# A change to a kernel

A Trainium2 kernel in raw Bass. Each change is traced through the code before it is run; then its result is given, and at the end why.

## The inputs

From the reference program:

~~~python
D_MODEL = 1024
BATCH = 1
SEQ = 512
DEPTH = 1
CHUNK = 64
D_MIX = D_MODEL
D_SSM = D_MIX // 2
SSM_GROUP = 16
N_SSM_GROUPS = D_SSM // SSM_GROUP
SSM_STATE = 64
D_CONV = D_MIX - D_SSM
CONV_WIDTH = 31
D_IN_PROJ = D_SSM + 2 * D_CONV
PEER_HEADS = 8
PEER_KEYS = 128
PEER_EXPERTS = PEER_KEYS * PEER_KEYS
PEER_TOPK = 16
PEER_DKEY = 256
PEER_HALF = PEER_DKEY // 2
PEER_BLOCK = 128
EPS = 1e-6
DT_MIN = 0.001
DT_MAX = 0.1
kernel_name = "hybrid_s5_conformer_peer_block"
~~~

The reference program's inputs, by name, type and shape:

~~~text
x: float32 [1, 512, 1024]
norm1_g: float32 [1, 1024]
w_in: float32 [1, 1024, 1536]
lam_re: float32 [1, 32, 64]
lam_im: float32 [1, 32, 64]
log_dt: float32 [1, 32]
ssm_b_re: float32 [1, 32, 64, 16]
ssm_b_im: float32 [1, 32, 64, 16]
ssm_c_re: float32 [1, 32, 16, 64]
ssm_c_im: float32 [1, 32, 16, 64]
ssm_d: float32 [1, 512]
glu_w: float32 [1, 32, 16, 16]
glu_b: float32 [1, 512]
conv_w: float32 [1, 31, 512]
conv_b: float32 [1, 512]
conv_ln_g: float32 [1, 512]
conv_ln_b: float32 [1, 512]
w_out: float32 [1, 1024, 1024]
norm2_g: float32 [1, 1024]
peer_wq: float32 [1, 1024, 2048]
peer_k1: float32 [1, 128, 128]
peer_k2: float32 [1, 128, 128]
peer_u: float32 [1, 16384, 1024]
peer_v: float32 [1, 16384, 1024]
final_g: float32 [1024]
~~~

## The kernel

This version passes the check below. Parts that the changes do not touch are left out, as marked.

~~~python
from contextlib import ExitStack
import numpy as np
import concourse.bass as bass
from concourse import mybir
F32 = mybir.dt.float32
F32R = mybir.dt.float32r
F16 = mybir.dt.float16
U32 = mybir.dt.uint32
ALU = mybir.AluOpType
ACT = mybir.ActivationFunctionType
AX_X = mybir.AxisListType.X
P = 128
D = 1024
T = 512
NC = D // P
GROUPS, CH, STATE = 32, 16, 64
PAIRS = GROUPS // 2
SUB = P // CH
NSUB = T // SUB
# ... lines 20 to 25 stand in the diff
EPS = 1e-6
WIN, WOUT, WQ = 0, 12, 20
UT = WQ + 2 * HEADS
VT = UT + KEYS
NTILES = VT + KEYS
ALONE = 32
STEP_TOK = 8
SPREAD = T // STEP_TOK
# ... lines 34 to 37 left out
GSCALE = 16384.0
EXP_AT = 18
V_G1, V_G2, V_GF, V_CB, V_LG, V_LB, V_D, V_GB, V_CW = 0, 8, 16, 24, 28, 32, 36, 40, 44
NV = V_CW + CT * WIDTH
S_LR, S_LI, S_DT, S_BR, S_BI, S_CR, S_CI = 0, 16, 32, 48, 304, 560, 816
NS = 1072
NEG = -3.0e38
TWO_PI = (6.28125, 0.0019350051879882812, 3.019916050e-07)
MAGIC = 12582912.0
PI_IN = 3.1415925
def wait(eng, sem, value):
    if not (isinstance(value, int) and value <= 0):
        eng.wait_ge(sem, value)
class Chain:
    def __init__(self, eng, sem):
        self.eng, self.sem, self.n = eng, sem, 0
    def step(self, ins):
        ins.then_inc(self.sem, 1)
        self.n += 1
        self.eng.wait_ge(self.sem, self.n)
def build(nc, vecs, ssm, xT, glu_bd, keys, tiles, outT):
    with ExitStack() as ctx:
        def sb(name, shape, dt=F32, c=ctx):
            return c.enter_context(nc.sbuf_tensor(name, shape, dt))
        def sem(name):
            return ctx.enter_context(nc.semaphore(name))
        vec = sb("vec", [P, NV])
        ones = sb("ones", [P, P])
        ident = sb("ident", [P, P])
        iota_row = sb("iota_row", [P, P])
        iota16 = sb("iota16", [P, TOPK])
        epsc = sb("epsc", [P, 1])
        rstd = sb("rstd", [P, T])
# ... lines 71 to 73 left out
        raw = sb("raw", [P, 2, D])
        w_hi = sb("w_hi", [P, 2, D], F32R)
        w_lo = sb("w_lo", [P, 2, D], F32R)
        keyT = sb("keyT", [P, 2, KEYS])
        PS = ctx.enter_context(nc.psum_tensor("PS", [P, 8, T], F32))
        u_scr = nc.dram_tensor("u_scr", [SUB, CH, GROUPS, NSUB], F32).ap()
        y_scr = nc.dram_tensor("y_scr", [GROUPS, CH, SUB, NSUB], F32).ap()
        act_scr = nc.dram_tensor("act_scr", [KEYS, P, T], F32).ap()
        gate_scr = nc.dram_tensor("gate_scr", [P, T // GCH, KEYS * GCH], F32).ap()
        pre = ExitStack()
        prm = sb("prm", [P, NS], F32, pre)
        bd = sb("bd", [P, CT, P], F32, pre)
        xuc = sb("xuc", [P, NC, T], F32, pre)
# ... lines 87 to 93 stand in the diff
        small = sb("small", [P, 12, PAIRS], F32, pre)
        cp_r = sb("cp_r", [P, PAIRS, SUB + 1, CH], F32, pre)
        cp_i = sb("cp_i", [P, PAIRS, SUB + 1, CH], F32, pre)
        m1 = sb("m1", [P, 2, PAIRS, P], F32, pre)
# ... lines 98 to 103 stand in the diff
        m2 = x2[:].rearrange("p c t -> p (c t)").rearrange("p (g m) -> p g m", g=GROUPS)
        tmp = big[:, 0:PAIRS * (SUB + 1) * CH]
        kimp = big[:, 0:4096].rearrange("p (g m) -> p g m", g=GROUPS)
        za, zb, zc, zt = (big[:, i * 1024:(i + 1) * 1024] for i in range(4))
        ysb = big[:, 0:2048]
        sq = big[:, 4096:8192].rearrange("p (c t) -> p c t", c=NC)
        ab_r = big[:, 4096:6144].rearrange("p (a j h) -> p a j h", a=PAIRS, j=SUB)
        ab_i = big[:, 6144:8192].rearrange("p (a j h) -> p a j h", a=PAIRS, j=SUB)
        u_sub = big[:, 4096:6144].rearrange("p (g c) -> p g c", g=GROUPS)
# ... lines 113 to 150 left out
        route.close()
        gst = sb("gst", [P, 2, KEYS, GCH], F32, peer)
        peer.close()
        late = ExitStack()
        g_in = sb("g_in", [P, 2, T // GCH, 2, GCH], F32, late)
        a_in = sb("a_in", [P, 2, 2, T], F32, late)
        wt = sb("wt", [P, 2, T], F32, late)
        wt_hi = sb("wt_hi", [P, 2, T], F32R, late)
# ... lines 159 to 166 stand in the diff
        mm_done = [sem(f"mm_done{s}") for s in range(2)]
        evacuated = [sem(f"evacuated{s}") for s in range(2)]
# ... lines 169 to 186 stand in the diff
        s_done, s_out, top_done, key_done, sub_done, exp_done, sel_done, selT_done, selT_out, wt_part = map(sem, (
            "s_done", "s_out", "top_done", "key_done", "sub_done", "exp_done", "sel_done", "selT_done", "selT_out",
            "wt_part"))
        oh_done = [sem(f"oh_done{s}") for s in range(OH)]
        g_mm = [sem(f"g_mm{s}") for s in range(OH)]
        g_out = [sem(f"g_out{s}") for s in range(OH)]
        g_stored = [sem(f"g_stored{s}") for s in range(2)]
        ga_in = [sem(f"ga_in{s}") for s in range(2)]
        wt_done = [sem(f"wt_done{s}") for s in range(2)]
        peer_done, fin_done, fsq_done, fms_done, fstd_done, out_ready, out_stored = map(sem, (
            "peer_done", "fin_done", "fsq_done", "fms_done", "fstd_done", "out_ready", "out_stored"))
        block = ctx.enter_context(nc.Block())
        TURN_TILES = SPREAD // TB
        TILE_GROUPS = STEP_TOK // GROUP
        SLOT_USES = P // GROUP // OH
        R_WOUT, R_WQ, R_U, R_V = WOUT // 2, WQ // 2, UT // 2, VT // 2
        R_SPREAD = R_U + ALONE // 2
        R_REST = R_SPREAD + SPREAD // 2
        @block.sync
        def _(sp):
            def load(r, s):
                wait(sp, lo_done[s], r)
# ... lines 209 to 219 stand in the diff
            for r in range(1, 4):
                load(r, 0)
                load(r, 1)
# ... lines 223 to 236 stand in the diff
            sp.wait_ge(k_out, 8)
            for j in range(SUB):
                n = (SUB - j) * CH
                sp.dma_start(m2[j * CH:(j + 1) * CH, :, j * CH:P], kimp[0:CH, :, 0:n]).then_inc(m2_in, 16)
            sp.wait_ge(y_out, 4)
            for i in range(SUB):
                for e in range(2):
                    sp.dma_start(y_scr.rearrange("(a e) h i c -> e i h a c", e=2)[e, i],
                                 ysb[i * CH:(i + 1) * CH, e * 1024:(e + 1) * 1024].rearrange("h (a c) -> h a c", a=PAIRS)
                                 ).then_inc(y_stored, 16)
            sp.dma_start(x2[:], xT).then_inc(x_again, 16)
            sp.wait_ge(y_stored, 16 * SUB * 2)
            sp.dma_start(y_t, y_scr.rearrange("(a q) h i c -> (q h) a (i c)", a=CT)).then_inc(y_in, 16)
# ... lines 250 to 255 left out
            def u_step(r, j, s):
                load(r + 1, s)
                sp.wait_ge(evacuated[s], r + 1)
# ... lines 259 to 264 left out
            def store_piece(turn, half, k):
# ... lines 266 to 270 left out
                dst = gate_scr[:, chunk:chunk + 1] if isinstance(turn, int) else gate_scr[:, bass.ds(chunk, 1)]
# ... lines 272 to 320 left out
        def _(pool):
            def split_lo(r, s):
                pool.wait_ge(hi_done[s], r + 1)
                pool.tensor_tensor(w_lo[:, s, :], raw[:, s, :], w_hi[:, s, :].bitcast(F32), ALU.subtract
                                   ).then_inc(lo_done[s], 1)
            for s in range(2):
                pool.sem_inc(act_stored[s], 16)
                pool.sem_inc(g_stored[s], 16 * PIECES)
            for b in range(OH):
                pool.sem_inc(g_out[b], 1)
                pool.sem_inc(g_mm[b], 1)
            pool.sem_inc(s_out, 1)
            pool.sem_inc(selT_out, 1)
            pool.iota(tab["kk"][:], [[0, PAIRS], [1, SUB + 1]], base=0, channel_multiplier=0,
                      allow_small_or_imprecise_dtypes=True).then_inc(iota_ok, 1)
            pool.memset(ones[:], 1.0).then_inc(const_ok, 1)
            pool.memset(epsc[:], EPS).then_inc(const_ok, 1)
            pool.memset(ident[:], 0.0).then_inc(const_ok, 1)
            pool.wait_ge(const_ok, 3)
            pool.affine_select(out=ident[:], in_=ident[:], compare_op=ALU.not_equal, fill=1.0, base=0,
                               pattern=[[-1, P]], channel_multiplier=1).then_inc(const_ok, 1)
            pool.memset(hc[:, :, 0:PAD], 0.0).then_inc(const_ok, 1)
            pool.iota(iota_row[:], [[1, P]], base=0, channel_multiplier=0,
                      allow_small_or_imprecise_dtypes=True).then_inc(const_ok, 1)
# ... lines 345 to 351 stand in the diff
                split_lo(r, 0)
                split_lo(r, 1)
        @block.scalar
        def _(act):
            def split_hi(r, s):
# ... lines 357 to 393 stand in the diff
                               PS[:, 4 + k % 4, :], ACT.Copy).then_inc(m1_out, 1)
            for k in range(8):
                act.wait_ge(k_part, k + 1)
# ... lines 397 to 402 stand in the diff
            for a in range(CT):
                act.wait_ge(xc_done, a + 1)
                act.activation(hc[:, a, 0:T], cv[:, a, :], ACT.Square).then_inc(csq_done, 1)
            act.wait_ge(var_done, 1)
            act.activation(sg[:, 0, :], PS[:, 3, :], ACT.Sqrt, bias=epsc[:], scale=1.0 / T).then_inc(cstd_done, 1)
            for a in range(CT):
                act.wait_ge(ypre_done, a + 1)
                act.activation(y_t[:, a, :], y_t[:, a, :], ACT.Gelu).then_inc(gelu_done, 1)
            for a in range(CT):
                act.wait_ge(glu_done, a + 1)
                act.activation(ysb[:, a * T:(a + 1) * T], PS[:, 4 + a, :], ACT.Sigmoid,
                               bias=vec[:, V_GB + a:V_GB + a + 1]).then_inc(gsig_done, 1)
            for a in range(CT):
                act.wait_ge(hn_done, a + 1)
                act.activation(cv[:, a, :], cv[:, a, :], ACT.Silu, bias=vec[:, V_LB + a:V_LB + a + 1],
                               scale=vec[:, V_LG + a:V_LG + a + 1]).then_inc(silu_done, 1)
            for a in range(CT):
                act.wait_ge(silu_done, a + 1)
                act.activation(rhs_hi[:, CT + a, :], cv[:, a, :], ACT.Copy).then_inc(rhs_hi_done, 1)
# ... lines 422 to 458 left out
            with act.Fori(0, TB) as it:
                for q in range(TURN_TILES):
                    u_step(it * (TURN_TILES // 2) + (R_SPREAD + q // 2),
                           it * (TURN_TILES // 2) + (ALONE // 2 + q // 2), q % 2)
                    half, w = q // (TURN_TILES // 2), q % (TURN_TILES // 2)
                    if w == 0:
                        act.wait_ge(g_stored[half], it * (16 * PIECES) + 16 * PIECES)
                    for b in range(TILE_GROUPS):
                        t0, o = w * STEP_TOK + b * GROUP, (q % 2) * TILE_GROUPS + b
                        act.wait_ge(g_mm[o], it * SLOT_USES + (q // 2 + 2))
                        act.activation(gst[:, half, :, t0:t0 + GROUP].rearrange("p i t -> p t i"),
                                       PS[:, 2 + o, :].rearrange("p (t i) -> p t i", t=GROUP), ACT.Copy,
                                       scale=1.0 / GSCALE).then_inc(g_out[o], 1)
# ... lines 472 to 474 left out
            with act.Fori(0, KEYS // 2 - 1) as it:
                for s in range(2):
                    split_hi(it + (R_V + 1), s)
            for c in range(NC):
                act.wait_ge(fin_done, c + 1)
                act.activation(fsq[:, c, :], x2[:, c, :], ACT.Square).then_inc(fsq_done, 1)
            act.wait_ge(fms_done, 1)
# ... lines 482 to 506 stand in the diff
                pe.wait_ge(ab_done, 1)
                if k >= 4:
                    pe.wait_ge(m1_out, k - 3)
                for a in range(4):
                    src = (ab_r, ab_i)[k // 4][:, (k % 4) * 4 + a].rearrange("p j h -> p (j h)")
                    mm = pe.transpose(PS[:, 4 + k % 4, a * P:(a + 1) * P], src, ident[:])
                mm.then_inc(m1_part, 1)
            for k in range(8):
                pe.wait_ge(cp_done, 1)
                pe.wait_ge(m1_out if k < 4 else k_out, 5 + k if k < 4 else k - 3)
                for w in range(4):
                    a, rows = (k // 2) * 4 + w, slice((k % 2) * STATE, (k % 2 + 1) * STATE)
                    for ri, (b0, cp) in enumerate(((S_BR, cp_r), (S_BI, cp_i))):
                        mm = pe.matmul(PS[0:CH, 4 + k % 4, w * P:(w + 1) * P],
                                       prm[rows, b0 + a * CH:b0 + (a + 1) * CH],
                                       cp[rows, a, 0:SUB, :].rearrange("p k h -> p (k h)"),
                                       start=(ri == 0), stop=(ri == 1))
                mm.then_inc(k_part, 1)
            pe.wait_ge(u_in, 16)
            pe.wait_ge(k_out, 8)
            for ri in range(2):
                for g in range(GROUPS):
                    a, rows = g // 2, slice((g % 2) * STATE, (g % 2 + 1) * STATE)
# ... lines 530 to 535 stand in the diff
                a, rows = g // 2, slice((g % 2) * STATE, (g % 2 + 1) * STATE)
                out = PS[:, 4 + 2 * (g % 2) + a // 8, (a % 8) * NSUB:(a % 8 + 1) * NSUB]
                pe.matmul(out, m2[:, g, :], u_sub[:, g, :], start=True, stop=False)
                pe.matmul(out, cp_r[rows, a, 1:SUB + 1, :].rearrange("p k h -> p (k h)"),
                          sp_r[rows, a, 0:NSUB], start=False, stop=False)
                mm = pe.matmul(out, cp_i[rows, a, 1:SUB + 1, :].rearrange("p k h -> p (k h)"),
# ... lines 542 to 551 stand in the diff
            pe.wait_ge(bd_in, 16)
            pe.wait_ge(y_out, 4)
# ... lines 554 to 572 stand in the diff
                    for b in range(TB):
                        mm = pe.matmul(PS[:, 4 + s, b * P:(b + 1) * P], q_sb[:, s, b * P:(b + 1) * P],
                                       keyT[:, s, :], start=True, stop=True)
                    mm.then_inc(s_done, 1)
            with pe.Fori(0, ALONE // 2) as it:
                for s in range(2):
                    stream(it + R_U, s)
            with pe.Fori(0, TB) as it:
                pe.wait_ge(sel_done, it + 1)
                pe.wait_ge(selT_out, it * 2 + 1)
                for k in range(3):
                    mm = pe.transpose(PS[:, 6, k * P:(k + 1) * P], sel_now[:, k, :], ident[:])
                mm.then_inc(selT_done, 1)
                for q in range(TURN_TILES):
                    stream(it * (TURN_TILES // 2) + (R_SPREAD + q // 2), q % 2)
                    for b in range(TILE_GROUPS):
# ... lines 589 to 591 left out
                        for t in range(GROUP):
                            out = PS[:, 2 + o, t * P:(t + 1) * P]
                            pe.matmul(out, oh_1[:, o, t, :], oh_gh[:, o, t, :], start=True, stop=False)
                            mm = pe.matmul(out, oh_1[:, o, t, :], oh_gl[:, o, t, :], start=False, stop=True)
# ... lines 596 to 599 left out
            def v_step(r, k, s, first, last):
# ... lines 601 to 603 left out
                for m in range(NC):
                    hi, lo = w_hi[:, s, m * P:(m + 1) * P], w_lo[:, s, m * P:(m + 1) * P]
                    pe.matmul(PS[:, m, :], hi, wt_hi[:, s, :], start=first, stop=False, skip_group_check=True)
                    pe.matmul(PS[:, m, :], hi, wt_lo[:, s, :], start=False, stop=False, skip_group_check=True)
                    mm = pe.matmul(PS[:, m, :], lo, wt_hi[:, s, :], start=False, stop=last, skip_group_check=True)
                    if last:
                        mm.then_inc(peer_done, 1)
                if not last:
                    mm.then_inc(mm_done[s], 1)
            for s in range(2):
                pe.wait_ge(evacuated[s], R_V)
# ... lines 615 to 623 left out
            for c in range(NC):
                pe.wait_ge(fsq_done, c + 1)
                mm = pe.matmul(PS[:, 0, :], ones[:], fsq[:, c, :], start=(c == 0), stop=(c == NC - 1))
            mm.then_inc(fms_done, 1)
        @block.vector
        def _(dve):
            ch = Chain(dve, dve_chain)
            step = ch.step
            tt, ts, stt = dve.tensor_tensor, dve.tensor_scalar, dve.scalar_tensor_tensor
            dt, lrdt, lidt, den, fr, fi, t1, t2, nr = (small[:, i, :] for i in range(9))
# ... lines 634 to 753 stand in the diff
            z_i = PS[:, 6:8, :].rearrange("p b (a c) -> p (b a) c", a=8)
            v3 = lambda x: x.rearrange("p (a c) -> p a c", a=PAIRS)
            rr, ri = rot_r[:, :, 0:NSUB], rot_i[:, :, 0:NSUB]
            tt(v3(za), z_r, rr, ALU.mult)
            step(tt(v3(zt), z_i, ri, ALU.mult))
            step(tt(za, za, zt, ALU.add))
            tt(v3(zb), z_i, rr, ALU.mult)
            step(tt(v3(zt), z_r, ri, ALU.mult))
            step(tt(zb, zb, zt, ALU.subtract))
            dve.tensor_copy(v3(zt), tab["mag"][:, :, SUB:SUB + 1].broadcast_to([P, PAIRS, NSUB]))
            step(dve.memset(small[:, 11, :], 0.0))
            step(dve.tensor_copy(v3(zt)[:, :, 0], small[:, 11, :]))
            step(dve.tensor_tensor_scan(zc, zt, za, 0.0, ALU.mult, ALU.add))
            step(dve.tensor_tensor_scan(za, zt, zb, 0.0, ALU.mult, ALU.add))
            dve.tensor_copy(sp_r[:, :, 0], small[:, 11, :])
            dve.tensor_copy(sp_i[:, :, 0], small[:, 11, :])
            tt(v3(zb), v3(zc), rr, ALU.mult)
            step(tt(v3(zt), v3(za), ri, ALU.mult))
            tt(sp_r[:, :, 1:NSUB + 1], v3(zb), v3(zt), ALU.subtract)
# ... lines 773 to 778 stand in the diff
                tt(cv[:, a, :], cv[:, a, :], sg[:, 1, :], ALU.subtract).then_inc(xc_done, 1)
            dve.wait_ge(cstd_done, 1)
            step(dve.reciprocal(sg[:, 0, :], sg[:, 0, :]))
            for a in range(CT):
                dve.wait_ge(csq_done, a + 1)
                dve.wait_ge(xc_done, a + 1)
                tt(cv[:, a, :], cv[:, a, :], sg[:, 0, :], ALU.mult).then_inc(hn_done, 1)
# ... lines 786 to 789 left out
            for a in range(CT):
                dve.wait_ge(gsig_done, a + 1)
                tt(y_t[:, a, :], y_t[:, a, :], ysb[:, a * T:(a + 1) * T], ALU.mult).then_inc(yssm_done, 1)
            for a in range(CT):
                dve.wait_ge(rhs_hi_done, NC + a + 1)
                tt(rhs_lo[:, CT + a, :], cv[:, a, :], rhs_hi[:, CT + a, :].bitcast(F32), ALU.subtract
                   ).then_inc(rhs_done, 1)
            for a in range(CT):
                dve.wait_ge(rhs_hi_done, NC + CT + a + 1)
                order = "p (c i) -> p i c"
                tt(rhs_lo[:, a, :].rearrange(order, i=SUB), y_t[:, a, :].rearrange("p (i c) -> p i c", i=SUB),
                   rhs_hi[:, a, :].bitcast(F32).rearrange(order, i=SUB), ALU.subtract).then_inc(rhs_done, 1)
# ... lines 802 to 815 left out
            with dve.Fori(0, HEADS) as it:
# ... lines 817 to 823 left out
                def top16(v, i, src, cut):
                    rows = range(len(v))
                    for j in rows:
                        ins = dve.max(v[j][:, 0:8], src[j])
                    stage(ins)
                    for j in rows:
                        dve.max_index(i[j][:, 0:8], v[j][:, 0:8], src[j])
                        ins = dve.match_replace(cut[j], v[j][:, 0:8], src[j], NEG)
                    stage(ins)
                    for j in rows:
                        ins = dve.max(v[j][:, 8:16], cut[j])
# ... lines 835 to 938 left out
    vecs = np.concatenate([channels(layer["norm1_g"]), channels(layer["norm2_g"]), channels(a["final_g"]),
                           channels(layer["conv_b"]), channels(layer["conv_ln_g"]), channels(layer["conv_ln_b"]),
                           channels(layer["ssm_d"]), channels(layer["glu_b"]), cw], axis=1)
# ... lines 942 to 946 left out
    xT = a["x"][0].T.reshape(NC, P, T).transpose(1, 0, 2)
# ... lines 948 to 970 left out
~~~

## The check

Each version is built for the chip and then run in the instruction-level simulator with its race detector on. The run must end, and the outputs must be finite and agree with the reference within bounds. A version can fail by a data race, a semaphore race, a deadlock, NaN or inf, wrong values, a read of memory that it has not written, or a refusal by the build. The simulator fills memory that was never written with NaN and refuses most reads of bytes that still belong to an earlier tile. The race detector takes semaphore waits and drains, with what follows from them, as order. Queue order serves between TensorE's matmuls and transposes, except in the row-tile case below; on another engine it does not order a compute instruction's write after an earlier compute instruction's read, whatever the distance. It also counts as data races, when nothing orders them, two engines on one PSUM bank and 32-partition quadrant, reads included; two matmuls from different row tiles of one tiling mode into one bank and quadrant; and two Pool instructions in which different Q7 cores both read or both write the same 16 partitions, the cores being counted from each operand's start partition. A wait on an engine's compute instruction covers its earlier compute instructions. Most reads of SBUF or PSUM bytes last written under another tensor's name are refused, padding included.

## Change 1, to the kernel above

~~~diff
--- before.py
+++ after.py
@@ -20,6 +20,8 @@
 CT = 4
 GPT = GROUPS // CT
 WIDTH = 31
+DCT = 3
+DIAGS = 8
 PAD = WIDTH - 1
 HEADS, KEYS, TOPK = 8, 128, 16
 TB = T // P
@@ -87,7 +89,7 @@
         hc = sb("hc", [P, CT, PAD + T], F32, pre)
         sg = sb("sg", [P, 2, T], F32, pre)
         names = ("kk", "exps", "phi", "turns", "red", "half", "mag", "sin", "sinh", "cos", "pr", "pi",
-                 "fpr", "fpi", "t9")
+                 "fpr", "fpi", "nfpr", "nfpi", "t9")
         tab = {n: sb("tab_" + n, [P, PAIRS, SUB + 1], F32, pre) for n in names}
         rev_r = sb("rev_r", [P, PAIRS, SUB], F32, pre)
         rev_i = sb("rev_i", [P, PAIRS, SUB], F32, pre)
@@ -98,6 +100,7 @@
         rot_r = sb("rot_r", [P, PAIRS, NSUB + 1], F32, pre)
         rot_i = sb("rot_i", [P, PAIRS, NSUB + 1], F32, pre)
         big = sb("big", [P, 8320], F32, pre)
+        diag = sb("diag", [P, DIAGS, P], F32, pre)
         pre.close()
         u_t = xuc[:, 0:CT, :]
         cv = xuc[:, CT:NC, :]
@@ -159,8 +162,9 @@
         wt_lo = sb("wt_lo", [P, 2, T], F32R, late)
         fsq = sb("fsq", [P, NC, T], F32, late)
         late.close()
-        vec_in, prm_in, x_in, bd_in, key_in, x_again = map(sem, (
-            "vec_in", "prm_in", "x_in", "bd_in", "key_in", "x_again"))
+        vec_in, prm_in, bd_in, key_in, x_again = map(sem, (
+            "vec_in", "prm_in", "bd_in", "key_in", "x_again"))
+        x_in = [sem(f"x_in{c}") for c in range(NC // 2)]
         raw_full = [sem(f"raw_full{s}") for s in range(2)]
         hi_done = [sem(f"hi_done{s}") for s in range(2)]
         lo_done = [sem(f"lo_done{s}") for s in range(2)]
@@ -169,18 +173,21 @@
         act_stored = [sem(f"act_stored{s}") for s in range(2)]
         const_ok, iota_ok = sem("const_ok"), sem("iota_ok")
         dve_chain, act_chain = sem("dve_chain"), sem("act_chain")
-        sq_done, ms_done, std_done, h_done, rhs_hi_done, rhs_done = map(sem, (
-            "sq_done", "ms_done", "std_done", "h_done", "rhs_hi_done", "rhs_done"))
-        dt_done, angle_done, trig_done, ab_done, cp_done = map(sem, (
-            "dt_done", "angle_done", "trig_done", "ab_done", "cp_done"))
+        sq_done, ms_done, std_done, rhs_hi_done, rhs_done = map(sem, (
+            "sq_done", "ms_done", "std_done", "rhs_hi_done", "rhs_done"))
+        dt_done, angle_done, trig_done, tab_done, ab_done, cp_done = map(sem, (
+            "dt_done", "angle_done", "trig_done", "tab_done", "ab_done", "cp_done"))
         m1_part, m1_out, k_part, k_out, m2_zero, m2_in = map(sem, (
             "m1_part", "m1_out", "k_part", "k_out", "m2_zero", "m2_in"))
         u_stored, u_in, z_done, z_read, sp_done, y_done, y_out, y_stored, y_in = map(sem, (
             "u_stored", "u_in", "z_done", "z_read", "sp_done", "y_done", "y_out", "y_stored", "y_in"))
         ypre_done, gelu_done, glu_done, gsig_done, yssm_done = map(sem, (
             "ypre_done", "gelu_done", "glu_done", "gsig_done", "yssm_done"))
-        tap_done, mean_done, xc_done, csq_done, var_done, cstd_done, hn_done, silu_done = map(
-            sem, ("tap_done", "mean_done", "xc_done", "csq_done", "var_done",
+        tap_done = [sem(f"tap_done{a}") for a in range(DCT)]
+        h_ready, pool_chain, sig_done, diag_done, diag_used, cv3_done = map(sem, (
+            "h_ready", "pool_chain", "sig_done", "diag_done", "diag_used", "cv3_done"))
+        mean_done, xc_done, csq_done, var_done, cstd_done, hn_done, silu_done = map(
+            sem, ("mean_done", "xc_done", "csq_done", "var_done",
                   "cstd_done", "hn_done", "silu_done"))
         sq2_done, ms2_done, std2_done, xn_done, xhi_done, xn_ready = map(sem, (
             "sq2_done", "ms2_done", "std2_done", "xn_done", "xhi_done", "xn_ready"))
@@ -209,11 +216,11 @@
                 sp.dma_start(raw[:, s, :], tiles[2 * r + s, :, :] if isinstance(r, int) else
                              tiles[bass.ds(r * 2 + s, 1), :, :].rearrange("a p n -> (a p) n")
                              ).then_inc(raw_full[s], 16)
+            sp.dma_start(vec[:], vecs).then_inc(vec_in, 16)
+            for c in range(NC // 2):
+                sp.dma_start(xuc[:, 2 * c:2 * c + 2, :], xT[:, 2 * c:2 * c + 2, :]).then_inc(x_in[c], 16)
+            load(0, 0)
             sp.dma_start(prm[:], ssm).then_inc(prm_in, 16)
-            sp.dma_start(vec[:], vecs).then_inc(vec_in, 16)
-            for c in range(0, NC, 4):
-                sp.dma_start(xuc[:, c:c + 4, :], xT[:, c:c + 4, :]).then_inc(x_in, 16)
-            load(0, 0)
             load(0, 1)
             sp.dma_start(bd[:], glu_bd).then_inc(bd_in, 16)
             sp.dma_start(keyT[:], keys).then_inc(key_in, 16)
@@ -223,14 +230,13 @@
             for s in range(2):
                 sp.wait_ge(evacuated[s], 2)
             for q in range(GPT):
-                for a in range(CT):
-                    sp.dma_start(u_scr[:, :, a * GPT + q, :].rearrange("j h c -> h j c"),
-                                 u_t[q * CH:(q + 1) * CH, a, :].rearrange("h (j c) -> h j c", j=SUB)
-                                 ).then_inc(u_stored, 16)
+                sp.dma_start(u_scr.rearrange("j h (a q) c -> q h a j c", q=GPT)[q],
+                             u_t[q * CH:(q + 1) * CH].rearrange("h a (j c) -> h a j c", j=SUB)
+                             ).then_inc(u_stored, 16)
             for r in range(4, R_WOUT + 1):
                 load(r, 0)
                 load(r, 1)
-            sp.wait_ge(u_stored, 16 * GROUPS)
+            sp.wait_ge(u_stored, 16 * GPT)
             sp.wait_ge(m1_part, 8)
             sp.dma_start(u_sub, u_scr.rearrange("j h g c -> (j h) g c")).then_inc(u_in, 16)
             sp.wait_ge(m2_zero, 1)
@@ -345,7 +351,33 @@
             pool.iota(iota16[:], [[1, TOPK]], base=0, channel_multiplier=0,
                       allow_small_or_imprecise_dtypes=True).then_inc(const_ok, 1)
             pool.memset(m2, 0.0).then_inc(m2_zero, 1)
-            for r in range(R_WQ):
+            chain = Chain(pool, pool_chain)
+            step, tt = chain.step, pool.tensor_tensor
+            def outer(k, x):
+                n = k.shape[-1]
+                return (k.rearrange("p a (k o) -> p a k o", o=1).broadcast_to([P, PAIRS, n, CH]),
+                        x.rearrange("p (a o h) -> p a o h", a=PAIRS, o=1).broadcast_to([P, PAIRS, n, CH]))
+            def cols(c0):
+                return prm[:, c0:c0 + PAIRS * CH]
+            t8 = tmp[:, 0:PAIRS * SUB * CH].rearrange("p (a k h) -> p a k h", a=PAIRS, k=SUB)
+            t9 = tmp.rearrange("p (a k h) -> p a k h", a=PAIRS, k=SUB + 1)
+            pool.wait_ge(prm_in, 16)
+            pool.wait_ge(tab_done, 1)
+            pool.wait_ge(ms_done, 1)
+            tt(ab_r, *outer(rev_r[:], cols(S_BR)), ALU.mult)
+            step(tt(t8, *outer(rev_i[:], cols(S_BI)), ALU.mult))
+            step(tt(ab_r, ab_r, t8, ALU.subtract))
+            tt(ab_i, *outer(rev_r[:], cols(S_BI)), ALU.mult)
+            step(tt(t8, *outer(rev_i[:], cols(S_BR)), ALU.mult))
+            step(tt(ab_i, ab_i, t8, ALU.add))
+            pool.sem_inc(ab_done, 1)
+            tt(cp_r[:], *outer(tab["fpr"][:], cols(S_CR)), ALU.mult)
+            step(tt(t9, *outer(tab["fpi"][:], cols(S_CI)), ALU.mult))
+            step(tt(cp_r[:], cp_r[:], t9, ALU.subtract))
+            tt(cp_i[:], *outer(tab["nfpr"][:], cols(S_CI)), ALU.mult)
+            step(tt(t9, *outer(tab["nfpi"][:], cols(S_CR)), ALU.mult))
+            tt(cp_i[:], cp_i[:], t9, ALU.add).then_inc(cp_done, 1)
+            for r in range(R_WOUT, R_WQ):
                 split_lo(r, 0)
                 split_lo(r, 1)
             with pool.Fori(R_WQ, NTILES // 2) as r:
@@ -357,37 +389,30 @@
                 wait(act, mm_done[s], r)
                 act.wait_ge(raw_full[s], r * 16 + 16)
                 act.activation(w_hi[:, s, :], raw[:, s, :], ACT.Copy).then_inc(hi_done[s], 1)
+            act.wait_ge(vec_in, 16)
+            for c in range(NC):
+                act.wait_ge(x_in[c // 2], 16)
+                act.activation(rhs_hi[:, c, :], xuc[:, c, :], ACT.Copy, scale=vec[:, V_G1 + c:V_G1 + c + 1]
+                               ).then_inc(rhs_hi_done, 1)
+            split_hi(0, 0)
+            split_hi(0, 1)
+            for c in range(NC):
+                act.activation(sq[:, c, :], xuc[:, c, :], ACT.Square).then_inc(sq_done, 1)
             act.wait_ge(prm_in, 16)
             act.activation(small[:, 0, :], prm[:, S_DT:S_DT + PAIRS], ACT.Exp).then_inc(dt_done, 1)
-            split_hi(0, 0)
-            for c in range(NC):
-                act.wait_ge(x_in, 32)
-                act.activation(sq[:, c, :], xuc[:, c, :], ACT.Square).then_inc(sq_done, 1)
-            act.wait_ge(ms_done, 1)
-            act.wait_ge(const_ok, 7)
-            act.activation(rstd[:], PS[:, 2, :], ACT.Sqrt, bias=epsc[:], scale=1.0 / D).then_inc(std_done, 1)
-            for c in range(NC):
-                act.wait_ge(h_done, c + 1)
-                act.activation(rhs_hi[:, c, :], xuc[:, c, :], ACT.Copy).then_inc(rhs_hi_done, 1)
-            for n in range(CT):
-                split_hi((n + 1) // 2, (n + 1) % 2)
-                act.wait_ge(mm_done[n % 2], n // 2 + 1)
-                act.activation(u_t[:, n, :].rearrange("p (j c) -> p c j", j=SUB),
-                               PS[:, n % 2, :].rearrange("p (c j) -> p c j", j=SUB), ACT.Copy
-                               ).then_inc(evacuated[n % 2], 1)
             act.wait_ge(angle_done, 1)
             act.activation(tab["mag"][:], tab["exps"][:], ACT.Exp).then_inc(trig_done, 1)
             act.activation(tab["sin"][:], tab["red"][:], ACT.Sin).then_inc(trig_done, 1)
             act.activation(tab["sinh"][:], tab["half"][:], ACT.Sin).then_inc(trig_done, 1)
-            for a in range(CT):
-                r = CT // 2 + a
-                split_hi(r, 1)
-                split_hi(r + 1, 0)
-                act.wait_ge(mm_done[1], r + 1)
-                if a >= 2:
-                    act.wait_ge(evacuated[0], a + 1)
-                act.activation(sg[:, a % 2, :], PS[:, 1, :], ACT.Sigmoid).then_inc(evacuated[1], 1)
-            split_hi(R_WOUT, 1)
+            act.wait_ge(ms_done, 1)
+            act.wait_ge(const_ok, 7)
+            act.activation(rstd[:], PS[:, 2, :], ACT.Sqrt, bias=epsc[:], scale=1.0 / D).then_inc(std_done, 1)
+            for n in range(WOUT):
+                split_hi(n // 2 + 1, n % 2)
+                if n >= CT and n % 2 == 1:
+                    a = (n - CT) // 2
+                    act.wait_ge(evacuated[1], CT // 2 + a + 1)
+                    act.activation(sg[:, a % 2, :], sg[:, a % 2, :], ACT.Sigmoid).then_inc(sig_done, 1)
             for k in range(8):
                 act.wait_ge(m1_part, k + 1)
                 act.activation(m1[:, k // 4, (k % 4) * 4:(k % 4) * 4 + 4, :].rearrange("p a m -> p (a m)"),
@@ -397,6 +422,11 @@
                 g0 = (k // 2) * 8
                 act.activation(kimp[0:CH, g0:g0 + 8, :].rearrange("p (a e) m -> p e a m", e=2)[:, k % 2],
                                PS[0:CH, 4 + k % 4, :].rearrange("p (a m) -> p a m", a=4), ACT.Copy).then_inc(k_out, 1)
+            for k in range(WIDTH):
+                wait(act, diag_used, k - DIAGS + 1)
+                w0 = V_CW + DCT * WIDTH + k
+                act.activation(diag[:, k % DIAGS, :], ident[:], ACT.Copy, scale=vec[:, w0:w0 + 1]
+                               ).then_inc(diag_done, 1)
             act.wait_ge(y_done, 1)
             for b in range(4):
                 act.activation(ysb[:, b * T:(b + 1) * T], PS[:, 4 + b, :], ACT.Copy).then_inc(y_out, 1)
@@ -482,25 +512,28 @@
             act.activation(rstd[:], PS[:, 0, :], ACT.Sqrt, bias=epsc[:], scale=1.0 / D).then_inc(fstd_done, 1)
         @block.tensor
         def _(pe):
-            def product(r, s, out, last=None):
+            def product(r, s, out, ready=None, n0=0):
                 pe.wait_ge(hi_done[s], r + 1)
                 pe.wait_ge(lo_done[s], r + 1)
                 for c in range(NC):
+                    if ready:
+                        pe.wait_ge(ready, n0 + c + 1)
                     hi, lo = w_hi[:, s, c * P:(c + 1) * P], w_lo[:, s, c * P:(c + 1) * P]
                     pe.matmul(out, hi, rhs_hi[:, c, :], start=(c == 0), stop=False)
                     pe.matmul(out, hi, rhs_lo[:, c, :], start=False, stop=False)
                     mm = pe.matmul(out, lo, rhs_hi[:, c, :], start=False, stop=(c == NC - 1))
                 mm.then_inc(mm_done[s], 1)
-            def stream(r, s):
+            def stream(r, s, ready=None, n0=0):
                 wait(pe, evacuated[s], r)
-                product(r, s, PS[:, s, :])
+                product(r, s, PS[:, s, :], ready, n0)
+            stream(0, 0, rhs_done)
+            stream(0, 1)
             pe.wait_ge(const_ok, 7)
             for c in range(NC):
                 pe.wait_ge(sq_done, c + 1)
                 mm = pe.matmul(PS[:, 2, :], ones[:], sq[:, c, :], start=(c == 0), stop=(c == NC - 1))
             mm.then_inc(ms_done, 1)
-            pe.wait_ge(rhs_done, NC)
-            for r in range(R_WOUT):
+            for r in range(1, R_WOUT):
                 stream(r, 0)
                 stream(r, 1)
             for k in range(8):
@@ -530,6 +563,16 @@
                     mm = pe.matmul(PS[rows, 4 + 2 * ri + a // 8, (a % 8) * NSUB:(a % 8 + 1) * NSUB],
                                    m1[:, ri, a, rows], u_sub[:, g, :], start=True, stop=True)
             mm.then_inc(z_done, 1)
+            pe.wait_ge(h_ready, 1)
+            for k in range(WIDTH):
+                pe.wait_ge(diag_done, k + 1)
+                pe.matmul(PS[:, 3, :], diag[:, k % DIAGS, :], hc[:, DCT, k:k + T], start=(k == 0),
+                          stop=(k == WIDTH - 1)).then_inc(diag_used, 1)
+            for a in range(DCT):
+                pe.wait_ge(tap_done[a], WIDTH)
+                pe.matmul(PS[:, 2, :], ones[:], cv[:, a, :], start=(a == 0), stop=False)
+            pe.wait_ge(cv3_done, 1)
+            pe.matmul(PS[:, 2, :], ones[:], cv[:, DCT, :], start=False, stop=True).then_inc(mean_done, 1)
             pe.wait_ge(m2_in, 16 * SUB)
             pe.wait_ge(sp_done, 1)
             for g in range(GROUPS):
@@ -542,10 +585,6 @@
                                sp_i[rows, a, 0:NSUB], start=False, stop=True)
             mm.then_inc(y_done, 1)
             for a in range(CT):
-                pe.wait_ge(tap_done, CT * WIDTH)
-                mm = pe.matmul(PS[:, 2, :], ones[:], cv[:, a, :], start=(a == 0), stop=(a == CT - 1))
-            mm.then_inc(mean_done, 1)
-            for a in range(CT):
                 pe.wait_ge(csq_done, a + 1)
                 mm = pe.matmul(PS[:, 3, :], ones[:], hc[:, a, 0:T], start=(a == 0), stop=(a == CT - 1))
             mm.then_inc(var_done, 1)
@@ -554,19 +593,21 @@
             for a in range(CT):
                 pe.wait_ge(gelu_done, a + 1)
                 pe.matmul(PS[:, 4 + a, :], bd[:, a, :], y_t[:, a, :], start=True, stop=True).then_inc(glu_done, 1)
-            pe.wait_ge(rhs_done, 2 * NC)
-            for r in range(R_WOUT, R_WQ):
-                stream(r, 0)
-                stream(r, 1)
-            for c in range(NC):
+            stream(R_WOUT, 0, rhs_done, NC)
+            stream(R_WOUT, 1)
+            def square_of(c):
                 pe.wait_ge(sq2_done, c + 1)
-                mm = pe.matmul(PS[:, 2, :], ones[:], sq[:, c, :], start=(c == 0), stop=(c == NC - 1))
-            mm.then_inc(ms2_done, 1)
-            pe.wait_ge(xn_ready, NC)
+                return pe.matmul(PS[:, 2, :], ones[:], sq[:, c, :], start=(c == 0), stop=(c == NC - 1),
+                                 skip_group_check=True)
+            for m in range(2, NC):
+                stream(R_WOUT + m // 2, m % 2)
+                square_of(m - 2)
+            square_of(NC - 2)
+            square_of(NC - 1).then_inc(ms2_done, 1)
             pe.wait_ge(key_in, 16)
             with pe.Fori(0, HEADS) as it:
-                for s in range(2):
-                    stream(it + R_WQ, s)
+                stream(it + R_WQ, 0, xn_ready)
+                stream(it + R_WQ, 1)
                 for s in range(2):
                     pe.wait_ge(evacuated[s], it + (R_WQ + 1))
                     pe.wait_ge(s_out, it * 2 + 1)
@@ -634,120 +675,138 @@
             lr, li = prm[:, S_LR:S_LR + PAIRS], prm[:, S_LI:S_LI + PAIRS]
             def per_k(x):
                 return x.rearrange("p (a k) -> p a k", k=1).broadcast_to([P, PAIRS, SUB + 1])
-            dve.wait_ge(dt_done, 1)
-            dve.wait_ge(iota_ok, 1)
-            tt(lrdt, lr, dt, ALU.mult)
-            step(tt(lidt, li, dt, ALU.mult))
-            tt(tab["exps"][:], per_k(lrdt), tab["kk"][:], ALU.mult)
-            step(tt(tab["phi"][:], per_k(lidt), tab["kk"][:], ALU.mult))
-            step(ts(tab["turns"][:], tab["phi"][:], 0.15915494309189535, MAGIC, ALU.mult, ALU.add))
-            step(ts(tab["turns"][:], tab["turns"][:], -MAGIC, None, ALU.add))
-            step(stt(tab["red"][:], tab["turns"][:], -TWO_PI[0], tab["phi"][:], ALU.mult, ALU.add))
-            step(stt(tab["phi"][:], tab["turns"][:], -TWO_PI[1], tab["red"][:], ALU.mult, ALU.add))
-            step(stt(tab["red"][:], tab["turns"][:], -TWO_PI[2], tab["phi"][:], ALU.mult, ALU.add))
-            step(ts(tab["red"][:], tab["red"][:], PI_IN, -PI_IN, ALU.min, ALU.max))
-            ts(tab["half"][:], tab["red"][:], 0.5, None, ALU.mult).then_inc(angle_done, 1)
-            dve.wait_ge(vec_in, 16)
-            dve.wait_ge(std_done, 1)
-            step(dve.reciprocal(rstd[:], rstd[:]))
-            def scale_rows(dst, src, g0, done):
-                for c in range(NC):
-                    stt(dst[:, c, :], src[:, c, :], vec[:, g0 + c:g0 + c + 1], rstd[:], ALU.mult, ALU.mult
-                        ).then_inc(done, 1)
-            dve.wait_ge(x_in, 32)
-            scale_rows(xuc, xuc, V_G1, h_done)
-            for c in range(NC):
-                dve.wait_ge(rhs_hi_done, c + 1)
-                tt(rhs_lo[:, c, :], xuc[:, c, :], rhs_hi[:, c, :].bitcast(F32), ALU.subtract).then_inc(rhs_done, 1)
-            dve.wait_ge(trig_done, 3)
-            step(tt(tab["cos"][:], tab["sinh"][:], tab["sinh"][:], ALU.mult))
-            step(ts(tab["cos"][:], tab["cos"][:], -2.0, 1.0, ALU.mult, ALU.add))
-            tt(tab["pr"][:], tab["mag"][:], tab["cos"][:], ALU.mult)
-            step(tt(tab["pi"][:], tab["mag"][:], tab["sin"][:], ALU.mult))
-            a_i = tab["pi"][:, :, 1]
-            ts(nr, tab["pr"][:, :, 1], -1.0, None, ALU.add)
-            tt(t1, lr, lr, ALU.mult)
-            step(tt(t2, li, li, ALU.mult))
-            step(tt(den, t1, t2, ALU.add))
-            dve.reciprocal(den, den)
-            tt(t1, nr, lr, ALU.mult)
-            step(tt(t2, a_i, li, ALU.mult))
-            tt(fr, t1, t2, ALU.add)
-            step(tt(small[:, 9, :], a_i, lr, ALU.mult))
-            step(tt(small[:, 10, :], nr, li, ALU.mult))
-            step(tt(fi, small[:, 9, :], small[:, 10, :], ALU.subtract))
-            tt(fr, fr, den, ALU.mult)
-            step(tt(fi, fi, den, ALU.mult))
-            tt(tab["fpr"][:], per_k(fr), tab["pr"][:], ALU.mult)
-            step(tt(tab["t9"][:], per_k(fi), tab["pi"][:], ALU.mult))
-            step(tt(tab["fpr"][:], tab["fpr"][:], tab["t9"][:], ALU.subtract))
-            tt(tab["fpi"][:], per_k(fr), tab["pi"][:], ALU.mult)
-            step(tt(tab["t9"][:], per_k(fi), tab["pr"][:], ALU.mult))
-            tt(tab["fpi"][:], tab["fpi"][:], tab["t9"][:], ALU.add)
-            for j in range(SUB):
-                dve.tensor_copy(rev_r[:, :, j], tab["pr"][:, :, SUB - 1 - j])
-                ins = dve.tensor_copy(rev_i[:, :, j], tab["pi"][:, :, SUB - 1 - j])
-            step(ins)
-            def outer(k, x):
-                n = k.shape[-1]
-                return (k.rearrange("p a (k o) -> p a k o", o=1).broadcast_to([P, PAIRS, n, CH]),
-                        x.rearrange("p (a o h) -> p a o h", a=PAIRS, o=1).broadcast_to([P, PAIRS, n, CH]))
-            def cols(c0):
-                return prm[:, c0:c0 + PAIRS * CH]
-            t8 = tmp[:, 0:PAIRS * SUB * CH].rearrange("p (a k h) -> p a k h", a=PAIRS, k=SUB)
-            t9 = tmp.rearrange("p (a k h) -> p a k h", a=PAIRS, k=SUB + 1)
-            flat = "p a k h -> p (a k h)"
-            dve.wait_ge(ms_done, 1)
-            tt(ab_r, *outer(rev_r[:], cols(S_BR)), ALU.mult)
-            step(tt(t8, *outer(rev_i[:], cols(S_BI)), ALU.mult))
-            step(tt(ab_r, ab_r, t8, ALU.subtract))
-            tt(ab_i, *outer(rev_r[:], cols(S_BI)), ALU.mult)
-            step(tt(t8, *outer(rev_i[:], cols(S_BR)), ALU.mult))
-            tt(ab_i, ab_i, t8, ALU.add).then_inc(ab_done, 1)
-            dve.wait_ge(ab_done, 1)
-            tt(cp_r[:], *outer(tab["fpr"][:], cols(S_CR)), ALU.mult)
-            step(tt(t9, *outer(tab["fpi"][:], cols(S_CI)), ALU.mult))
-            step(tt(cp_r[:], cp_r[:], t9, ALU.subtract))
-            tt(cp_i[:], *outer(tab["fpr"][:], cols(S_CI)), ALU.mult)
-            step(tt(t9, *outer(tab["fpi"][:], cols(S_CR)), ALU.mult))
-            stt(cp_i[:].rearrange(flat), cp_i[:].rearrange(flat), -1.0, tmp, ALU.mult, ALU.subtract
-                ).then_inc(cp_done, 1)
-            dve.memset(rot_r[:, :, 0:1], 1.0)
-            dve.memset(rot_i[:, :, 0:1], 0.0)
-            dve.tensor_copy(rot_r[:, :, 1:2], tab["cos"][:, :, SUB:SUB + 1])
-            step(dve.tensor_copy(rot_i[:, :, 1:2], tab["sin"][:, :, SUB:SUB + 1]))
-            dve.wait_ge(cp_done, 1)
-            n = 1
-            while n < NSUB:
+            def angles():
+                dve.wait_ge(dt_done, 1)
+                dve.wait_ge(iota_ok, 1)
+                tt(lrdt, lr, dt, ALU.mult)
+                step(tt(lidt, li, dt, ALU.mult))
+                tt(tab["exps"][:], per_k(lrdt), tab["kk"][:], ALU.mult)
+                step(tt(tab["phi"][:], per_k(lidt), tab["kk"][:], ALU.mult))
+                step(ts(tab["turns"][:], tab["phi"][:], 0.15915494309189535, MAGIC, ALU.mult, ALU.add))
+                step(ts(tab["turns"][:], tab["turns"][:], -MAGIC, None, ALU.add))
+                step(stt(tab["red"][:], tab["turns"][:], -TWO_PI[0], tab["phi"][:], ALU.mult, ALU.add))
+                step(stt(tab["phi"][:], tab["turns"][:], -TWO_PI[1], tab["red"][:], ALU.mult, ALU.add))
+                step(stt(tab["red"][:], tab["turns"][:], -TWO_PI[2], tab["phi"][:], ALU.mult, ALU.add))
+                step(ts(tab["red"][:], tab["red"][:], PI_IN, -PI_IN, ALU.min, ALU.max))
+                ts(tab["half"][:], tab["red"][:], 0.5, None, ALU.mult).then_inc(angle_done, 1)
+            def powers():
+                dve.wait_ge(trig_done, 3)
+                step(tt(tab["cos"][:], tab["sinh"][:], tab["sinh"][:], ALU.mult))
+                step(ts(tab["cos"][:], tab["cos"][:], -2.0, 1.0, ALU.mult, ALU.add))
+                tt(tab["pr"][:], tab["mag"][:], tab["cos"][:], ALU.mult)
+                step(tt(tab["pi"][:], tab["mag"][:], tab["sin"][:], ALU.mult))
+                a_i = tab["pi"][:, :, 1]
+                ts(nr, tab["pr"][:, :, 1], -1.0, None, ALU.add)
+                tt(t1, lr, lr, ALU.mult)
+                step(tt(t2, li, li, ALU.mult))
+                step(tt(den, t1, t2, ALU.add))
+                dve.reciprocal(den, den)
+                tt(t1, nr, lr, ALU.mult)
+                tt(small[:, 9, :], a_i, lr, ALU.mult)
+                tt(small[:, 10, :], nr, li, ALU.mult)
+                step(tt(t2, a_i, li, ALU.mult))
+                tt(fr, t1, t2, ALU.add)
+                step(tt(fi, small[:, 9, :], small[:, 10, :], ALU.subtract))
+                tt(fr, fr, den, ALU.mult)
+                step(tt(fi, fi, den, ALU.mult))
+            def f_powers():
+                tt(tab["fpr"][:], per_k(fr), tab["pr"][:], ALU.mult)
+                tt(tab["fpi"][:], per_k(fr), tab["pi"][:], ALU.mult)
+                step(tt(tab["t9"][:], per_k(fi), tab["pi"][:], ALU.mult))
+                step(tt(tab["fpr"][:], tab["fpr"][:], tab["t9"][:], ALU.subtract))
+                step(tt(tab["t9"][:], per_k(fi), tab["pr"][:], ALU.mult))
+                step(tt(tab["fpi"][:], tab["fpi"][:], tab["t9"][:], ALU.add))
+                ts(tab["nfpr"][:], tab["fpr"][:], -1.0, None, ALU.mult)
+                ts(tab["nfpi"][:], tab["fpi"][:], -1.0, None, ALU.mult)
+                for j in range(SUB):
+                    dve.tensor_copy(rev_r[:, :, j], tab["pr"][:, :, SUB - 1 - j])
+                    ins = dve.tensor_copy(rev_i[:, :, j], tab["pi"][:, :, SUB - 1 - j])
+                ins.then_inc(tab_done, 1)
+            def rotations(n):
+                if n == 1:
+                    dve.memset(rot_r[:, :, 0:1], 1.0)
+                    dve.memset(rot_i[:, :, 0:1], 0.0)
+                    dve.tensor_copy(rot_r[:, :, 1:2], tab["cos"][:, :, SUB:SUB + 1])
+                    step(dve.tensor_copy(rot_i[:, :, 1:2], tab["sin"][:, :, SUB:SUB + 1]))
                 lo, hi = slice(1, n + 1), slice(n + 1, 2 * n + 1)
                 wr = rot_r[:, :, n:n + 1].broadcast_to([P, PAIRS, n])
                 wi = rot_i[:, :, n:n + 1].broadcast_to([P, PAIRS, n])
-                ta = hc[:, 0, PAD:PAD + PAIRS * n].rearrange("p (a k) -> p a k", a=PAIRS)
-                tb = hc[:, 1, PAD:PAD + PAIRS * n].rearrange("p (a k) -> p a k", a=PAIRS)
+                ta = hc[:, 1, PAD:PAD + PAIRS * n].rearrange("p (a k) -> p a k", a=PAIRS)
+                tb = hc[:, 2, PAD:PAD + PAIRS * n].rearrange("p (a k) -> p a k", a=PAIRS)
                 tt(rot_r[:, :, hi], rot_r[:, :, lo], wr, ALU.mult)
                 tt(ta, rot_i[:, :, lo], wi, ALU.mult)
                 tt(rot_i[:, :, hi], rot_r[:, :, lo], wi, ALU.mult)
                 step(tt(tb, rot_i[:, :, lo], wr, ALU.mult))
                 tt(rot_r[:, :, hi], rot_r[:, :, hi], ta, ALU.subtract)
                 step(tt(rot_i[:, :, hi], rot_i[:, :, hi], tb, ALU.add))
-                n *= 2
-            for a in range(CT):
-                r = CT // 2 + a
-                dve.wait_ge(mm_done[0], r + 1)
-                dve.wait_ge(evacuated[1], r + 1)
-                tt(hc[:, a, PAD:PAD + T], PS[:, 0, :], sg[:, a % 2, :], ALU.mult).then_inc(evacuated[0], 1)
-                dve.wait_ge(evacuated[0], r + 1)
-                if a == 0:
-                    dve.wait_ge(const_ok, 7)
-                ts(cv[:, a, :], hc[:, a, 0:T], vec[:, V_CW + a * WIDTH:V_CW + a * WIDTH + 1],
-                   vec[:, V_CB + a:V_CB + a + 1], ALU.mult, ALU.add).then_inc(tap_done, 1)
-            with dve.Fori(0, WIDTH - 1) as k:
-                for a in range(CT):
-                    dve.wait_ge(tap_done, k * CT + (a + 1))
-                    w = vec[:, bass.ds(k + (V_CW + a * WIDTH + 1), 1)]
-                    stt(cv[:, a, :], hc[:, a, bass.ds(k + 1, T)], w, cv[:, a, :], ALU.mult, ALU.add
-                        ).then_inc(tap_done, 1)
-            dve.wait_ge(tap_done, CT * WIDTH)
+            def tap(a, k):
+                w = vec[:, V_CW + a * WIDTH + k:V_CW + a * WIDTH + k + 1]
+                if k == 0:
+                    ins = ts(cv[:, a, :], hc[:, a, 0:T], w, vec[:, V_CB + a:V_CB + a + 1], ALU.mult, ALU.add)
+                else:
+                    dve.wait_ge(tap_done[a], k)
+                    ins = stt(cv[:, a, :], hc[:, a, k:k + T], w, cv[:, a, :], ALU.mult, ALU.add)
+                ins.then_inc(tap_done[a], 1)
+            def scale_rows(dst, src, g0, done):
+                for c in range(NC):
+                    stt(dst[:, c, :], src[:, c, :], vec[:, g0 + c:g0 + c + 1], rstd[:], ALU.mult, ALU.mult
+                        ).then_inc(done, 1)
+            def split_lo(n):
+                r, s = n // 2, n % 2
+                dve.wait_ge(hi_done[s], r + 1)
+                tt(w_lo[:, s, :], raw[:, s, :], w_hi[:, s, :].bitcast(F32), ALU.subtract).then_inc(lo_done[s], 1)
+            def gate_h(a):
+                dve.wait_ge(sig_done, a + 1)
+                step(tt(hc[:, a, PAD:PAD + T], hc[:, a, PAD:PAD + T], sg[:, a % 2, :], ALU.mult))
+                if a < DCT:
+                    tap(a, 0)
+                else:
+                    dve.sem_inc(h_ready, 1)
+            dve.wait_ge(vec_in, 16)
+            for c in range(NC):
+                dve.wait_ge(rhs_hi_done, c + 1)
+                stt(rhs_lo[:, c, :], xuc[:, c, :], vec[:, V_G1 + c:V_G1 + c + 1], rhs_hi[:, c, :].bitcast(F32),
+                    ALU.mult, ALU.subtract).then_inc(rhs_done, 1)
+            split_lo(0)
+            split_lo(1)
+            angles()
+            dve.wait_ge(std_done, 1)
+            step(dve.reciprocal(rstd[:], rstd[:]))
+            dve.wait_ge(const_ok, 7)
+            between = {0: [powers], 1: [f_powers], 2: [lambda: [rotations(n) for n in (1, 2, 4, 8)]],
+                       3: [lambda: rotations(16)], 4: [lambda: rotations(32)]}
+            TAPS_A_TILE = 4
+            n_taps = 1
+            for n in range(WOUT):
+                r, s, a = n // 2, n % 2, (n - CT) // 2
+                dve.wait_ge(mm_done[s], r + 1)
+                if n < CT:
+                    tt(u_t[:, n, :].rearrange("p (j c) -> p c j", j=SUB),
+                       PS[:, s, :].rearrange("p (c j) -> p c j", j=SUB),
+                       rstd[:].rearrange("p (c j) -> p c j", j=SUB), ALU.mult).then_inc(evacuated[s], 1)
+                elif s == 0:
+                    tt(hc[:, a, PAD:PAD + T], PS[:, 0, :], rstd[:], ALU.mult).then_inc(evacuated[0], 1)
+                else:
+                    tt(sg[:, a % 2, :], PS[:, 1, :], rstd[:], ALU.mult).then_inc(evacuated[1], 1)
+                if n + 2 < WOUT:
+                    split_lo(n + 2)
+                for work in between.get(n, []):
+                    work()
+                if n > CT and s == 0:
+                    gate_h(a - 1)
+                if n > CT + 1:
+                    for k in range(n_taps, n_taps + TAPS_A_TILE):
+                        tap(0, k)
+                    n_taps += TAPS_A_TILE
+            gate_h(CT - 1)
+            for k in range(n_taps, WIDTH):
+                tap(0, k)
+            with dve.Fori(1, WIDTH) as k:
+                for a in range(1, DCT):
+                    dve.wait_ge(tap_done[a], k)
+                    w = vec[:, bass.ds(k + (V_CW + a * WIDTH), 1)]
+                    stt(cv[:, a, :], hc[:, a, bass.ds(k, T)], w, cv[:, a, :], ALU.mult, ALU.add
+                        ).then_inc(tap_done[a], 1)
             dve.wait_ge(z_done, 1)
             dve.wait_ge(m2_in, 16 * SUB)
             z_r = PS[:, 4:6, :].rearrange("p b (a c) -> p (b a) c", a=8)
@@ -773,6 +832,8 @@
             step(tt(sp_i[:, :, 1:NSUB + 1], v3(zc), ri, ALU.mult))
             step(tt(v3(zb), v3(za), rr, ALU.mult))
             tt(sp_i[:, :, 1:NSUB + 1], sp_i[:, :, 1:NSUB + 1], v3(zb), ALU.add).then_inc(sp_done, 1)
+            dve.wait_ge(diag_used, WIDTH)
+            ts(cv[:, DCT, :], PS[:, 3, :], vec[:, V_CB + DCT:V_CB + DCT + 1], None, ALU.add).then_inc(cv3_done, 1)
             dve.wait_ge(mean_done, 1)
             step(ts(sg[:, 1, :], PS[:, 2, :], 1.0 / (CT * P), None, ALU.mult))
             for a in range(CT):
~~~

### Trace

1. The hunks, in order.
   - Constants `DCT`, `DIAGS`; new tables `nfpr`, `nfpi` (576 B per partition each) and `diag` (4096 B).
   - Semaphores: `x_in` split in four, `h_done` gone, `tap_done` split in three; `tab_done`, `h_ready`, `pool_chain`, `sig_done`, `diag_done`, `diag_used`, `cv3_done` are new.
   - SP: loads reordered, the `u_scr` store done in 8 DMAs.
   - Pool: takes over `ab_r`, `ab_i`, `cp_r`, `cp_i`, and splits `w_lo` only from `R_WOUT` on.
   - ACT: `rhs_hi` from unnormalised x times gain, in-place sigmoid, 31 diagonals.
   - PE: `product` gets per-chunk waits, conv channel block 3 goes to bank 3, the mean goes to bank 2 in pieces, the second-norm squares are interleaved.
   - DVE: evacuates banks 0 and 1 with `rstd`, splits `w_lo` for tiles 0 to 11, interleaves taps, adds the bias of block 3.

2. First norm. Is `rstd` applied correctly after the product? `rstd[:]` varies along tokens, the free dim of both `rhs` and `PS`, and the ones-matmul makes it equal on all partitions, so scaling the output columns is equivalent. `rhs_lo` is x·g − `rhs_hi`, read after `rhs_hi_done` c+1. The first-use waits `ready=rhs_done, n0=0` want c+1, and DVE increments for c = 0..7 in that order, so chunk c is present.

3. Can DVE write `u_t` over `xuc` while x is still read? ACT's squares are ordered by `std_done` through `ms_done`. DVE's own earlier reads are ordered by `rhs_done` to PE, then `mm_done[0]` ≥ 1 back to DVE. The `cv` half follows the same path.

4. Weights pipeline. DVE `split_lo(0)` to `split_lo(11)` gives `lo_done[s]` values 1 to 6; Pool starts at r = 6 behind `hi_done[s]` ≥ 7, which ACT gives only after `mm_done[s]` ≥ 6, itself behind `lo_done` 6. No two increments compete. ACT's loop n = 0..11 covers `split_hi` r = 1..6. At n = 5 ACT waits `evacuated[1]` ≥ 3, the third DVE increment on that slot (n = 1, 3, 5); DVE at n = 5 needs only `mm_done[1]` ≥ 3. At n = 11 the value is 6 on both sides. The cycle ACT–DVE–PE advances.

5. Gate and taps. `gate_h(0)` runs at n = 6, `gate_h(1)` at 8, `gate_h(2)` at 10, `gate_h(3)` after the loop. `sig_done` follows `evacuated[1]`, which covers DVE's earlier write of `hc`. `sg` slot 0 is rewritten at n = 9, after the chained read at 6. Taps of block 0: four each at n = 6..11 make k = 1..24, then 25..30, ending at 31 increments. Rotation scratch in `hc` blocks 1 and 2 ends with a chained step at n = 4, before block 1 is written at 6.

6. Pool arithmetic. `tab_done` sits on DVE's last reversal copy and covers `fpr`, `fpi`, `nfpr`, `nfpi`. `ms_done` frees `sq`, whose bytes hold `ab_r` and `ab_i`. Every dependent pair has a `step`; all operands start at partition 0 on 128 partitions and lie in SBUF, so the missing PSUM port of that engine does not matter. `cp_i` = −fpr·C_i − fpi·C_r, as before.

7. Diagonals. `diag` slot 0 is rewritten at k = 8 after `diag_used` ≥ 1, and at k = 30 slot 6 waits for 23. PE writes bank 3, DVE reads it after `diag_used` ≥ 31, and the later variance matmul waits on `csq_done`, behind DVE's `xc_done`. The mean group in bank 2 has no other writer while open.

8. `u_stored`: 8 DMAs of 16 give 128 = `16 * GPT`; the four-dim destination covers h, a, j, c of one q.

9. Second use of the chunk waits: `stream(R_WOUT, 0, rhs_done, NC)` replaces `pe.wait_ge(rhs_done, 2 * NC)`. In `product` the wait before chunk c is now 8 + c + 1, so chunk 0 needs 9. Which chunk makes 9? The DVE code, unchanged and printed, first runs `tt(rhs_lo[:, CT + a, :], ...).then_inc(rhs_done, 1)` for a = 0..3, so values 9, 10, 11, 12 mean chunks 4, 5, 6, 7. Only the next loop writes `rhs_lo[:, a, :]`, giving 13 to 16 for chunks 0 to 3.
   - c = 0: PE waits 9, reads `rhs_lo[:, 0, :]`, which is written with increment 13.
   - c = 3: PE waits 12, reads chunk 3, written with 16.
   - c = 4: PE waits 13, reads chunk 4, done since 9.

10. Does something else order chunks 0 to 3? PE's preceding waits are `gelu_done`, `y_out`, `bd_in`, and then `hi_done`, `lo_done` and `evacuated` of r = 6. DVE writes `rhs_lo[:, 0, :]` after `rhs_hi_done` ≥ 13, later than `yssm_done` on its own queue; none of PE's waits follows from that. The matching `rhs_hi` writes are partly unseen, but the `rhs_lo` conflict needs only printed lines. PE's read and DVE's write of chunk 0 are thus unordered, and under this ordering the old first-norm bytes may be multiplied. The bytes were written before under the same name, so no unwritten read arises.

11. Remaining places. `xn_ready` per chunk depends on left-out lines. The interleaved `square_of` needs `sq2_done` for tile m−2 before tile m+1 streams; the ACT order is left out, so nothing is settled there. SBUF growth is about 5.1 KiB in the `pre` scope, and the total cannot be formed.

12. Weighing: the waits of step 9 count increments in an order that differs from the chunk order, so PE reads `rhs_lo` chunks 0 to 3 without order against DVE's writes. Wrong values would follow as well, but the race detector should meet the unordered read and write first. The forecast is a data race on `rhs_lo` at the first output-projection tile.

Verdict before the run: it fails with a data race (chance of passing: 4 in 100).

### Result

The version failed with a data race.

~~~text
RaceCondition: Single-core race (core 0)
READ(rhs_hi) without proper synchronization with prior op WRITE(rhs_hi) which is Activation instruction #112, but this READ is only synchronized with Activation instructions through #108.
Prior Instruction I-1097 : ACT Activation wait:S[yssm_done]>=1 out=[dt.float32r@rhs_hi_set:[[4096, 128], [1, 8], [8, 64]]] in=[dt.float32@big_set+4096:[[8320, 128], [1, 512]], 0, 1, 0] func=ActivationFunctionType.Copy  update:S[rhs_hi_done]++1
Current Instruction I-2352 :  PE Matmult wait:S[rhs_done]>=9 out=[dt.float32@PS_set:[[4096, 128], [1, 512]]] in=[dt.float32r@rhs_hi_set:[[4096, 128], [1, 512]], dt.float32r@w_hi_set:[[2048, 128], [1, 128]]] start_tensor_calc=True stop_tensor_calc=False tile_size=(128, 128) tile_position=(0, 0) 
~~~

## Trying a fix

Step 9 found this: the PE matmul at `rhs_done` >= 9 reads chunk 0, whose `rhs_hi` write, Activation #112 behind `yssm_done`, is uncovered; only #108, chunk 4, is. The repair must match chunk order to increment order; rotating `product` by CT keeps the per-chunk overlap.

~~~diff
--- before.py
+++ after.py
@@ -513,18 +513,19 @@
         @block.tensor
         def _(pe):
-            def product(r, s, out, ready=None, n0=0):
+            def product(r, s, out, ready=None, n0=0, first=0):
                 pe.wait_ge(hi_done[s], r + 1)
                 pe.wait_ge(lo_done[s], r + 1)
-                for c in range(NC):
+                for i in range(NC):
+                    c = (i + first) % NC
                     if ready:
-                        pe.wait_ge(ready, n0 + c + 1)
+                        pe.wait_ge(ready, n0 + i + 1)
                     hi, lo = w_hi[:, s, c * P:(c + 1) * P], w_lo[:, s, c * P:(c + 1) * P]
-                    pe.matmul(out, hi, rhs_hi[:, c, :], start=(c == 0), stop=False)
+                    pe.matmul(out, hi, rhs_hi[:, c, :], start=(i == 0), stop=False)
                     pe.matmul(out, hi, rhs_lo[:, c, :], start=False, stop=False)
-                    mm = pe.matmul(out, lo, rhs_hi[:, c, :], start=False, stop=(c == NC - 1))
+                    mm = pe.matmul(out, lo, rhs_hi[:, c, :], start=False, stop=(i == NC - 1))
                 mm.then_inc(mm_done[s], 1)
-            def stream(r, s, ready=None, n0=0):
+            def stream(r, s, ready=None, n0=0, first=0):
                 wait(pe, evacuated[s], r)
-                product(r, s, PS[:, s, :], ready, n0)
+                product(r, s, PS[:, s, :], ready, n0, first)
             stream(0, 0, rhs_done)
             stream(0, 1)
@@ -594,5 +595,5 @@
                 pe.wait_ge(gelu_done, a + 1)
                 pe.matmul(PS[:, 4 + a, :], bd[:, a, :], y_t[:, a, :], start=True, stop=True).then_inc(glu_done, 1)
-            stream(R_WOUT, 0, rhs_done, NC)
+            stream(R_WOUT, 0, rhs_done, NC, CT)
             stream(R_WOUT, 1)
             def square_of(c):
~~~

Waits 9 to 12 now guard chunks 4 to 7 and waits 13 to 16 guard chunks 0 to 3, as DVE completes them. DVE's waits on `rhs_hi_done` carry the `rhs_hi` writes along. The start and stop flags follow the issue order, so the group opens and closes once. Other calls keep `first=0`. No memory or semaphore is added. The main risk is a hidden fault in the later squares or in the left-out producers of `xn_ready`. Chance of passing: 86 in 100.

The patched version passed the check.

The patched version passed, so the run confirms that chunks 4 to 7 and then 0 to 3 match the order of the increments, with no second fault in the simulator; it was not run on a chip. The patch cures the fault: each wait covers the chunk read after it. It gives up neither the per-chunk waits nor any other hunk. The try said that the repair must match chunk order to increment order. That is one way; a wait for each chunk's own count in the old reading order, or the one wait for `2 * NC`, would order these reads too. Step 9 had found the early wait on `rhs_lo`; `rhs_hi` and Activation #112 come from the message. The ACT copies into `rhs_hi` chunks 0 to 3 stand in left-out lines, so that each comes before the DVE increment for its chunk rests on the pass. No hunk was tested alone.

## Why change 1 failed

Before the change one wait, `pe.wait_ge(rhs_done, 2 * NC)`, stood ahead of the first output-projection tile. It covered all eight chunks whatever order DVE finished them in. A wait for a partial count of one engine's compute increments covers the increments up to that count in the producer's own order, the producer's compute instructions before them, and what the producer had itself waited for by then, but not the producer's increments after that count.

The deciding rule comes from the code and the message. The Trainium skill's overview says that engines synchronise only through semaphores, so a chip could multiply first-norm data too (not run).

The trace in hindsight. Step 9 decided it, and its counts hold: "PE waits 9, reads `rhs_lo[:, 0, :]`, which is written with increment 13". Step 12 forecast the race on `rhs_lo`, where the message names `rhs_hi`.

Step 10 chose the `rhs_lo` conflict because the matching `rhs_hi` writes are partly left out. The message reports the `rhs_hi` conflict of the same early wait, which PE meets first because each chunk's first matmul reads `rhs_hi` with `w_hi`.

Step 11 left `xn_ready` and `sq2_done` open on left-out lines. The patched version keeps `square_of` and the per-chunk waits on `xn_ready`, so its pass settles both for the simulator only.

To carry over. When one wait for a full count is split into per-chunk waits, list the chunk behind each increment in the producer's program order, for every use of the shared helper, and check that each read comes after a wait for at least the count that belongs to its chunk.
